# A change to a kernel

A Trainium2 kernel in raw Bass. Each change is traced through the code before it is run; then its result is given, and at the end why.

## The inputs

From the reference program:

~~~python
D_MODEL = 1024
BATCH = 1
SEQ = 128
DEPTH = 2
DEC_BATCH = 1
DEC_SEQ = 256
PAST_LEN = 128
GRID_W = 64
FN_WIDTH = D_MODEL // 4
FN_GROUPS = 4
FN_GROUP_DIM = FN_WIDTH // FN_GROUPS
DA_WIDTH = D_MODEL // 2
DA_HEADS = 4
DA_VDIM = DA_WIDTH // DA_HEADS
DA_HALF = DA_VDIM // 2
HG_WIDTH = D_MODEL // 4
HG_HEADS = 4
HG_DK = HG_WIDTH // HG_HEADS
HG_DV = HG_WIDTH // HG_HEADS
MIX_WIDTH = FN_WIDTH + DA_WIDTH + HG_WIDTH
PROJ_WIDTH = FN_WIDTH + 3 * DA_WIDTH + 5 * HG_WIDTH
CHUNK = 64
Q_BLOCK = 128
ROPE_THETA = 10000.0
N_EXPERTS = 64
TOP_K = 8
N_GROUPS = 8
TOPK_GROUPS = 4
D_EXPERT = 128
D_SHARED = 128
ROUTED_SCALE = 2.5
EPS = 1e-6
kernel_name = "hybrid_fnet_diffattn_hgrn2_moe_dit_step"
_drawn_inputs = setup_inputs
def setup_inputs(seed: int = 0) -> dict:
    key = jax.random.key(seed)
    ks = jax.random.split(key, 26)
    def nrm(k, shape, s):
        return jax.random.normal(k, shape, jnp.float32) * s
    return {
        'x_prompt': nrm(ks[0], (BATCH, SEQ, D_MODEL), 1.0),
        'x_sample': nrm(ks[1], (DEC_BATCH, DEC_SEQ, D_MODEL), 1.0),
        'cache_k': nrm(ks[2], (DEC_BATCH, DEPTH, PAST_LEN, DA_HEADS, 2 * DA_HALF), 1.0),
        'cache_v': nrm(ks[3], (DEC_BATCH, DEPTH, PAST_LEN, DA_HEADS, DA_VDIM), 1.0),
        'state_hgrn': nrm(ks[4], (DEC_BATCH, DEPTH, 2, HG_HEADS, HG_DK, HG_DV), 0.5),
        'c': nrm(ks[5], (DEC_BATCH, D_MODEL), 1.0),
        'c_ctx': nrm(ks[6], (D_MODEL,), 1.0),
        'w_ada': nrm(ks[7], (DEPTH, D_MODEL, 6 * D_MODEL), 0.5 * D_MODEL ** -0.5),
        'b_ada': nrm(ks[8], (DEPTH, 6 * D_MODEL), 0.02),
        'norm_g': 1.0 + nrm(ks[9], (DEPTH, 2, D_MODEL), 0.02),
        'w_in': nrm(ks[10], (DEPTH, D_MODEL, PROJ_WIDTH), D_MODEL ** -0.5),
        'w_fourier': nrm(ks[11], (DEPTH, FN_WIDTH, FN_WIDTH), FN_WIDTH ** -0.5),
        'lambdas': nrm(ks[12], (DEPTH, 4, DA_HALF), 0.1),
        'attn_norm_g': 1.0 + nrm(ks[13], (DEPTH, DA_VDIM), 0.02),
        'lower_bounds': nrm(ks[14], (DEPTH, 2, HG_WIDTH), 1.0),
        'hg_norm_g': 1.0 + nrm(ks[15], (DEPTH, HG_DV), 0.02),
        'w_out': nrm(ks[16], (DEPTH, MIX_WIDTH, D_MODEL), MIX_WIDTH ** -0.5),
        'w_router': nrm(ks[17], (DEPTH, D_MODEL, N_EXPERTS), D_MODEL ** -0.5),
        'router_bias': nrm(ks[18], (DEPTH, N_EXPERTS), 0.01),
        'w_gate': nrm(ks[19], (DEPTH, N_EXPERTS, D_MODEL, D_EXPERT), D_MODEL ** -0.5),
        'w_up': nrm(ks[20], (DEPTH, N_EXPERTS, D_MODEL, D_EXPERT), D_MODEL ** -0.5),
        'w_down': nrm(ks[21], (DEPTH, N_EXPERTS, D_EXPERT, D_MODEL), D_EXPERT ** -0.5),
        'ws_gate': nrm(ks[22], (DEPTH, D_MODEL, D_SHARED), D_MODEL ** -0.5),
        'ws_up': nrm(ks[23], (DEPTH, D_MODEL, D_SHARED), D_MODEL ** -0.5),
        'ws_down': nrm(ks[24], (DEPTH, D_SHARED, D_MODEL), D_SHARED ** -0.5),
        'final_g': 1.0 + nrm(ks[25], (D_MODEL,), 0.02),
    }
def setup_inputs(seed=0):
    import zlib
    import numpy as np
    out = dict(_drawn_inputs(seed))
    spreads = {}
    factors = {'state_hgrn': 5.483, 'hg_norm_g': 2.892, 'final_g': 2.779}
    for name, (base, spread) in spreads.items():
        noise = np.random.default_rng([zlib.crc32(name.encode()), seed]).standard_normal(out[name].shape)
        drawn = base * np.exp(spread * noise) if base else spread * noise
        out[name] = jnp.asarray(drawn.astype(out[name].dtype))
    for name, factor in factors.items():
        out[name] = (out[name] * factor).astype(out[name].dtype)
    return out
~~~

## The kernel

This version passes the check below. Parts that the changes do not touch are left out, as marked.

~~~python
from contextlib import ExitStack
import concourse.bass as bass
from concourse import mybir
F32 = mybir.dt.float32
F32R = mybir.dt.float32r
U8 = mybir.dt.uint8
I32 = mybir.dt.int32
U32 = mybir.dt.uint32
ALU = mybir.AluOpType
ACT = mybir.ActivationFunctionType
AX = mybir.AxisListType
P = 128
# ... lines 13 to 20 left out
NSLOT = 2
# ... lines 22 to 36 left out
    out, at = {}, 0
# ... lines 38 to 41 left out
class Signal:
    def __init__(self, sem, start=0, layer=1):
        self.sem, self.start, self.layer = sem, start, layer
    def at(self, l, n):
        return self.start + l * self.layer + n
class InOrder:
    def __init__(self, eng, sem):
        self.eng, self.sem, self.n = eng, sem, 0
    def after(self, ins):
        self.n += 1
        ins.then_inc(self.sem, 1)
        self.eng.wait_ge(self.sem, self.n)
class Banks:
    def __init__(self, banks, full, empty, depth):
        self.banks, self.full_sem, self.empty_sem = banks, full, empty
# ... lines 57 to 60 left out
    def plan(self, phase, stage, n, bank=None, each=1):
        for i in range(n):
            b = bank[i] if bank is not None else self.turn % 8
            if bank is None:
                self.turn += 1
            self.plan_one(phase, stage, i, b, each)
    def plan_one(self, phase, stage, i, bank, each=1):
# ... lines 68 to 71 left out
    def _at(self, stage, i, more, phase=None):
# ... lines 73 to 75 left out
    def bank_of(self, stage, i=0):
        return self.banks[self.uses[self.phase][stage, i][0]]
    def claim(self, pe, stage, i=0, more=0):
        b, v = self._at(stage, i, more)
        pe.wait_ge(self.empty_sem[b], v + 1)
        return self.banks[b]
    def filled(self, ins, stage, i=0):
        ins.then_inc(self.full_sem[self.uses[self.phase][stage, i][0]], 1)
    def read(self, eng, stage, i=0, more=0, phase=None):
        b, v = self._at(stage, i, more + 1, phase)
        eng.wait_ge(self.full_sem[b], v)
        return self.banks[b]
    def emptied(self, ins, stage, i=0):
        ins.then_inc(self.empty_sem[self.uses[self.phase][stage, i][0]], 1)
    def wait_emptied(self, eng, stage, i=0, more=0):
        b, v = self._at(stage, i, more + 1)
        eng.wait_ge(self.empty_sem[b], v + 1)
def trunk_program(nc, T, CF, CM, y_prompt, y_sample, new_k, new_v, new_state):
    DEPTH, _, _, DH, VD = T["cache_k"].shape[1], 0, 0, T["cache_k"].shape[3], T["cache_k"].shape[4]
    D = T["x_prompt"].shape[2]
    NJ = D // P
    NTILE = (T["x_prompt"].shape[1] + T["x_sample"].shape[1]) // P
    TOK = NTILE * P
    SPAN = (slice(0, P), slice(P, TOK))
    DK = VD // 2
    HH, HK = T["state_hgrn"].shape[3], T["state_hgrn"].shape[4]
    HW = HH * HK
    DA = DH * VD
    FN = T["w_fourier"].shape[1]
# ... lines 105 to 109 left out
    KEYS = TOK + T["cache_k"].shape[2]
    SCALE = DK ** -0.5
    Q0, K0, V0, HQ0, HI0, HB0 = FN, FN + DA, FN + 2 * DA, FN + 3 * DA, FN + 3 * DA + HW, FN + 3 * DA + 3 * HW
    assert PROJ == HB0 + 2 * HW and NTILE == 3 and D == 1024 and E % NSLOT == 0
    ctx = ExitStack()
    with ctx:
# ... lines 116 to 147 left out
        mixT = big[:, :].rearrange("p (j t) -> p j t", j=NJ)
# ... lines 149 to 151 left out
        w_shared = aT[:, :, :, :].rearrange("p d i t -> p (d i t)")
        y_sum = w_shared.rearrange("p (i d) -> p i d", i=NTILE)
        work_at = nc.sbuf_base + -nc.sbuf_base % 32
        work = sb("work", [P, 12 * TOK])
# ... lines 156 to 158 left out
        xT = sb("xT", [P, 2, NJ, P])
        w_lo = [overlay("w_lo0", [P, UNIT], aT_at), overlay("w_lo1", [P, UNIT], xT_at)]
        assert UNIT <= 6 * TOK
        def part(a, b, inner=TOK):
            return work[:, a * TOK:b * TOK].rearrange("p (c t) -> p c t", t=inner)
# ... lines 164 to 185 left out
        w_four = mixer(2, FN)
        w_router = sb("w_router", [P, NJ, E])
        cache_k = mixer(DA)
# ... lines 189 to 196 left out
        qT = mixer(DH, TOK)
        kT = mixer(DH, KEYS)
        val = mixer(NTILE, DA)
        k_rows = mixer(DA)
        rot_t = mixer(2, 256)
# ... lines 202 to 210 left out
        wT = hflat[:, 6 * TOK:8 * TOK].rearrange("p (a t) -> p a t", a=2)
        logf = mixer(NTILE, 2 * HW)
        att = logf
        att_r = sb("att_r", [P, 2, NTILE * DH])
        u_fn = mixer(NTILE, FN)
        ho = u_fn
        four1 = part(0, 4)
        att_sq = part(0, 4, DA)
        zT = part(4, 6)
        hqT = mixer(2, TOK)
        hv = mixer(NTILE, HW)
        gate_o = mixer(NTILE, HW)
        kk = part(6, 10, 2 * HW)
        kkT = hflat[:, 0:4 * TOK].rearrange("p (g t) -> p g t", g=4)
        cum = hflat[:, 4 * TOK:8 * TOK].rearrange("p (g t) -> p g t", g=4)
        qdec = big[:, 2 * TOK:6 * TOK].rearrange("p (g t) -> p g t", g=4)
        kdec = logf[:, :, :].rearrange("p i f -> p (i f)")[:, 0:4 * HW].rearrange("p (g f) -> p g f", g=4)
        diff = part(0, 4)
        inverse = part(2, 4)
        key_side = work[:, 4 * TOK:8 * TOK].rearrange("p (a c t) -> p a c t", a=2, c=2)
        query_side = work[:, 8 * TOK:12 * TOK].rearrange("p (a c t) -> p a c t", a=2, c=2)
        st_out = sb("st_out", [P, 4, HK])
        st_mid = sb("st_mid", [P, 4, HK])
# ... lines 234 to 237 left out
        at = [0]
# ... lines 239 to 280 left out
        def const(name):
            a, b = coff[name]
            return consts[:, a:b]
        ident = const("ident")
        rows_dram = nc.dram_tensor("rows_scratch", (TOK, D), F32, kind="Internal").ap()
        sums_dram = nc.dram_tensor("sums_scratch", (TOK * TOP_K, D), F32, kind="Internal").ap()
        banks = Banks([ctx.enter_context(nc.psum_tensor(f"bank{b}", [P, 512], F32)) for b in range(8)],
                      [sem(f"bank{b}_full") for b in range(8)], [sem(f"bank{b}_empty") for b in range(8)], DEPTH)
        CUTS = len(HALVES)
        NLEV = CUTS + 2
        banks.plan("start", "xT", 2 * NTILE)
        banks.turn = 0
        UNITS = [(t, hd) for t in range(NTILE) for hd in range(DH)]
        NU = len(UNITS)
# ... lines 295 to 303 stand in the diff
                    banks.plan(f"layer{l}", stage, 2)
                for use in range(2 * NTILE * n, 2 * NTILE * (n + 1)):
                    banks.plan_one(f"layer{l}", "lev", use, banks.turn % 8)
                    banks.turn += 1
            for stage, n in (("st", 2), ("ho", 2)):
                banks.plan(f"layer{l}", stage, n)
            ring6 = 0
            for u in range(NU + 3):
                if u < NU:
                    for m in range(2):
                        banks.plan_one(f"layer{l}", "sc", 2 * u + m, ring6 % 6)
                        ring6 += 1
                if 2 <= u < NU + 2:
                    banks.plan_one(f"layer{l}", "wT", u - 2, ring6 % 6)
                    ring6 += 1
                if u >= 3 and UNITS[u - 3][1] == 0:
                    banks.plan_one(f"layer{l}", "o", UNITS[u - 3][0], 6 + UNITS[u - 3][0] % 2)
# ... lines 321 to 341 left out
        params_in = sem("params_in")
        slot_full = [sem(f"slot{s}_full") for s in range(NSLOT)]
        slot_read = sem("slot_read")
        aT_zero = Signal(sem("aT_zero"))
# ... lines 346 to 370 left out
        rope_done = Signal(sem("rope_done"))
        fgate_ready = Signal(sem("fgate_ready"))
        logf_ready = Signal(sem("logf_ready"))
        kk_ready = Signal(sem("kk_ready"))
# ... lines 375 to 408 left out
        def in_cols(l, c0, n):
            return w_in_v[l][:, :, c0:c0 + n]
        def modulation_blocks(l, m):
            return [(f"ada{m}", [(4, 1024, 0, w_ada_v[l][:, 4 * half:4 * half + 4, m * D:(m + 1) * D])]) for half in range(2)]
        fixed = []
        for l in range(DEPTH):
# ... lines 415 to 425 stand in the diff
                blocks.append(("out", [(4, 1024, 0, w_out_v[l][:, 4 * half:4 * half + 4, :])]))
            blocks += modulation_blocks(l, 5)
            assert len(blocks) % NSLOT == 0
            fixed.append(blocks)
        landed, fix_sum = [[] for _ in range(DEPTH)], [[0] * NSLOT for _ in range(DEPTH)]
        for l in range(DEPTH):
            for b, (_, parts) in enumerate(fixed[l]):
                fix_sum[l][b % NSLOT] += 16 * len(parts)
                landed[l].append(fix_sum[l][b % NSLOT])
# ... lines 435 to 439 left out
        total = {kind: len(units) for kind, units in UNITS_BY_KIND.items()}
# ... lines 441 to 478 left out
        NUNIT = 2 * len(split_blocks[0])
# ... lines 480 to 484 left out
        w_used = Signal(sem("w_used"), 0, NUNIT - len(unit_fill))
        w_hi_ready, w_lo_ready = Signal(sem("w_hi_ready"), 0, NUNIT), Signal(sem("w_lo_ready"), 0, NUNIT)
        def unit_used(eng, l, u):
            if u in unit_fill:
                banks.read(eng, *unit_fill[u])
            else:
                eng.wait_ge(w_used.sem, w_used.at(l, sum(1 for k in range(u + 1) if k not in unit_fill)))
# ... lines 492 to 507 left out
        NCONST, NPARAM = 7, 10
# ... lines 509 to 512 left out
        def _(sp):
# ... lines 514 to 517 left out
            sp.dma_start(cond[:, 0, :], T["c_ctx"].rearrange("(p j) -> p j", j=NJ)).then_inc(consts_in, 16)
# ... lines 519 to 521 left out
            for l in range(DEPTH):
                banks.enter("layer", l)
                for b, (_, parts) in enumerate(fixed[l]):
                    slot_released(sp, l, b)
                    for j, n, at, src in parts:
                        dst = ring[:, b % NSLOT, at:at + j * n].rearrange("p (j n) -> p j n", j=j)
                        sp.dma_start(dst, src).then_inc(slot_full[b % NSLOT], 16)
                def load_owner(i, w):
                    dst, full, _ = load_slot(i)
                    sources = (w_gate_all, w_up_all, w_down_all)
                    if w < E:
                        e = sp.value_load(owner_i[0:1, w:w + 1], min_val=0, max_val=E - 1)
                        for k, src in enumerate(sources):
                            sp.dma_start(dst[:, k * D:(k + 1) * D], src[bass.ds(e + l * E, 1)].rearrange("o p n -> (o p) n")).then_inc(full, 16)
# ... lines 536 to 563 left out
        def _(pool):
# ... lines 565 to 576 left out
            for l in range(DEPTH):
                pool.wait_ge(x_ready.sem, x_ready.at(l, 0))
                for dst, src in (
# ... lines 580 to 584 left out
                    (w_four[:, :, :], T["w_fourier"][l].rearrange("(c p) n -> p c n", p=P)),
                    (w_router[:, :, :], T["w_router"][l].rearrange("(p j) e -> p j e", j=NJ)),
                    (cache_k[:, :], T["cache_k"][0][l].rearrange("t h d -> t (h d)")),
                    (cache_v[:, :], T["cache_v"][0][l].rearrange("t h d -> t (h d)")),
                    (state0[:, :, :], T["state_hgrn"][0][l].rearrange("d (a b) k v -> (b k) (d a) v", b=2)),
# ... lines 590 to 599 stand in the diff
                pool.dma_start(new_state[0][l].rearrange("d (a b) k v -> (b k) (d a) v", b=2), st_out[:, :, :])\
                    .then_inc(results_out, 16)
                banks.read(pool, "ho", 1)
                for i, src in enumerate((T["ws_gate"][l].rearrange("(p j) f -> p (j f)", j=NJ),
                                         T["ws_up"][l].rearrange("(p j) f -> p (j f)", j=NJ), T["ws_down"][l])):
                    pool.dma_start(w_shared[:, i * D:(i + 1) * D], src).then_inc(shared_in, 16)
# ... lines 606 to 630 left out
        def _(pe):
            mm = nc.tensor.matmul
            tr = nc.tensor.transpose
# ... lines 634 to 651 left out
            for l in range(DEPTH):
# ... lines 653 to 675 left out
                def modulation_turned(m):
                    for c in range(2):
                        banks.wait_emptied(pe, f"ada{m}", c)
                    for half in range(2):
                        bk = banks.claim(pe, f"modT{m}", half)
                        for j in range(4):
                            last = tr(bk[:, j * P:(j + 1) * P], mod_rows[:, m % 2, 4 * half + j:D:NJ], ident)
                        banks.filled(last, f"modT{m}", half)
# ... lines 684 to 686 left out
                if l == 0:
                    modulation_turned(0)
                    modulation_product(1)
# ... lines 690 to 696 stand in the diff
                        for i in range(n):
                            if k == 0:
                                banks.claim(pe, stage, i)
# ... lines 700 to 714 stand in the diff
                        for t in range(NTILE):
                            if k == 0:
                                banks.claim(pe, stage, t)
                            bk = banks.bank_of(stage, t)
# ... lines 719 to 724 stand in the diff
                                banks.filled(last, stage, t)
                        if k < len(units) - 1:
# ... lines 727 to 739 stand in the diff
                    last = tr(bk[:, i * P:(i + 1) * P], kT[:, i, 0:P], ident)
                banks.filled(last, "k_rows")
                bk = banks.claim(pe, "ckT")
                pe.wait_ge(params_in, l * (16 * NPARAM) + 16 * NPARAM)
# ... lines 744 to 756 stand in the diff
                        banks.wait_emptied(pe, "fn", 0)
                        mm(bk[:, 0:P], u_fn[:, 0, c * P:(c + 1) * P], const(cc), start=True, stop=True)
                        for t in range(2):
                            banks.wait_emptied(pe, "fn", 1 + t)
                            last = mm(bk[:, P:TOK], u_fn[:, 1 + t, c * P:(c + 1) * P], const(cl)[:, t * 256:(t + 1) * 256],
                                      start=(t == 0), stop=(t == 1))
                        banks.filled(last, "four1", 2 * c + k)
                for c in range(2):
                    bk = banks.claim(pe, "zT", c)
                    for k, name in enumerate(("c_chan", "s_chan")):
                        banks.wait_emptied(pe, "four1", 2 * c + k)
                        last = mm(bk[:, 0:TOK], const(name), four1[:, 2 * c + k, :], start=(k == 0), stop=(k == 1))
                    banks.filled(last, "zT", c)
                for c in range(2):
                    bk = banks.claim(pe, "fnT", c)
                    for k in range(2):
# ... lines 773 to 797 stand in the diff
                        modulation_turned(2)
                    if n == 2:
                        modulation_product(3)
                    if n == 3:
                        modulation_turned(3)
                    ka, qa = key_side[:, n % 2, :, :], query_side[:, n % 2, :, :]
                    pe.wait_ge(pair_ready.sem, pair_ready.at(l, n + 1))
                    for t in range(NTILE):
                        for odd in range(2):
                            use = (n * NTILE + t) * 2 + odd
                            bk = banks.claim(pe, "lev", use)
                            r = slice(HK * odd, HK * (odd + 1))
                            for c in range(2):
                                last = mm(bk[:, c * P:(c + 1) * P], ka[r, c, t * P:(t + 1) * P],
                                          qa[r, c, t * P:(t + 1) * P], start=True, stop=True)
                            banks.filled(last, "lev", use)
                pe.wait_ge(kdec_ready.sem, kdec_ready.at(l, 1))
                for i, tiles in enumerate(((0, 0), (1, 2))):
                    bk = banks.claim(pe, "st", i)
                    for d, t in enumerate(tiles):
                        for a in range(2):
                            last = mm(bk[:, (2 * d + a) * P:(2 * d + a + 1) * P], kdec[:, 2 * i + d, a * P:(a + 1) * P],
# ... lines 820 to 824 left out
                for odd in range(2):
                    bk = banks.claim(pe, "ho", odd)
                    r = slice(HK * odd, HK * (odd + 1))
                    for t in range(NTILE):
                        for c in range(2):
# ... lines 830 to 833 left out
                            if t > 0:
                                for d in range(2):
                                    src = state0 if (t == 1) == (d == 0) else st_mid
# ... lines 837 to 839 left out
                pe.wait_ge(rope_done.sem, rope_done.at(l, 1))
                banks.wait_emptied(pe, "ckT")
# ... lines 842 to 884 left out
                for c in range(2):
                    banks.wait_emptied(pe, "fnT", c)
# ... lines 887 to 1058 left out
        def _(act_e):
# ... lines 1060 to 1063 left out
            af(scond[:, :, :], cond[:, :, :].rearrange("p s j -> p j s"), ACT.Silu).then_inc(scond_ready, 1)
            act_e.wait_ge(scond_ready, 1)
            act_e.wait_ge(lb_diff, 1)
            af(kk[:, 1:3, :], kk[:, 1:3, :], ACT.Exp).then_inc(lb_exp, 1)
# ... lines 1068 to 1080 left out
            for l in range(DEPTH):
                banks.enter("layer", l)
                def split(units):
                    for u in units:
                        if u >= 2:
                            unit_used(act_e, l, u - 2)
                        block_in(act_e, l, split_blocks[l][u // 2])
                        af(w_hi[u % 2][:, :], unit_src(l, u), ACT.Copy).then_inc(w_hi_ready.sem, 1)
# ... lines 1089 to 1092 left out
                def h_high(nth):
                    late_modulated(nth, 0, 0)
                    for j in range(NJ):
# ... lines 1096 to 1099 left out
                        af(h_hi[:, j, :], h[:, j, :], ACT.Copy).then_inc(h_hi_ready.sem, 1)
# ... lines 1101 to 1103 left out
                else:
                    split(range(0, 2))
                root_of_mean("ms1")
                if l == 0:
                    rows_of_modulation(l, 1)
                    split(range(0, 1))
                h_high(1)
                split(range(1 if l == 0 else 2, 4))
                def heads_out(stage, dst):
# ... lines 1113 to 1135 stand in the diff
                    af(kk[:, t, HW:2 * HW], bk[:, 0:HW], ACT.Sigmoid, scale=-1.0)
# ... lines 1137 to 1157 stand in the diff
                for g in range(4):
                    bk = banks.read(act_e, "cum", g)
                    banks.emptied(af(cum[:, g, :], bk[:, 0:TOK], ACT.Copy), "cum", g)
                banks.read(act_e, "past", 1)
                for i in range(2):
                    bk = banks.read(act_e, "past", i)
                    banks.emptied(af(kdec[:, 2 * i:2 * i + 2, :], bk[:, :], ACT.Exp), "past", i)
                for g in range(4):
                    banks.wait_emptied(act_e, "cum", g)
# ... lines 1167 to 1172 stand in the diff
                    if n == 4:
                        rows_of_modulation(l, 3)
                    act_e.wait_ge(diff_ready.sem, diff_ready.at(l, n + 1))
                    if n < CUTS:
                        w = HALVES[n]
                        for d in range(2):
                            dv = flat(diff[:, 2 * d:2 * d + 2, :]).rearrange("p (b w) -> p b w", w=2 * w)
                            early, late = (-1.0, 1.0) if d == 0 else (1.0, -1.0)
                            af(dv[:, :, 0:w], dv[:, :, 0:w], ACT.Exp, scale=early)
                            last = af(dv[:, :, w:2 * w], dv[:, :, w:2 * w], ACT.Exp, scale=late)
                    else:
                        after(af(inverse, diff[:, 0:2, :], ACT.Exp, scale=-1.0))
                        last = af(diff[:, 0:2, :], diff[:, 0:2, :], ACT.Exp)
                    last.then_inc(fac_ready.sem, 1)
                for odd in range(2):
                    bk = banks.read(act_e, "ho", odd)
                    src = bk[:, 0:6 * HK].rearrange("p (i a d) -> p i a d", i=NTILE, a=2)
                    of_heads = lambda ap: ap.rearrange("p i (a b d) -> p i a b d", a=2, b=2)[:, :, :, odd, :]
                    af(of_heads(ho[:, :, :]), src, ACT.Copy)
                    banks.emptied(af(of_heads(ho_sq), src, ACT.Square), "ho", odd)
                for u in range(NU + 3):
                    if u < NU:
                        nk = P if UNITS[u][0] == 0 else KEYS - P
# ... lines 1196 to 1213 left out
                af(ho_r[:, 1, :], ho_r[:, 0, :], ACT.Sqrt, bias=eps_t[:, :], scale=1.0 / HK).then_inc(roots_ready.sem, 1)
# ... lines 1215 to 1249 left out
                for n in range(NUNITS):
# ... lines 1251 to 1253 left out
                    af(sil[:, n % 2, :], bk[:, 0:P], ACT.Silu).then_inc(sil_ready.sem, 1)
# ... lines 1255 to 1279 left out
        def _(dve):
            tt, ts, stt = nc.vector.tensor_tensor, nc.vector.tensor_scalar, nc.vector.scalar_tensor_tensor
            copy, red = nc.vector.tensor_copy, nc.vector.tensor_reduce
# ... lines 1283 to 1291 left out
            copy(scond_wide[:, :, 0:2], scond[:, :, :]).then_inc(scond_spread, 1)
            after(tt(kk[:, 0, :], lb_all[:, 0, :], lb_all[:, 1, :], ALU.max))
            tt(kk[:, 1:3, :], lb_all[:, :, :], kk[:, 0, :].unsqueeze(1).broadcast_to([P, 2, 2 * HW]), ALU.subtract).then_inc(lb_diff, 1)
# ... lines 1295 to 1320 left out
            def modulated(l, nth, m):
                for j in range(NJ):
                    dve.wait_ge(h_scaled.sem, h_scaled.at(l, 2 * (nth - 1) + j // 4 + 1))
                    ts(h[:, j, SPAN[0]], h[:, j, SPAN[0]], gain[:, j, 0:1], mod[:, m, j, 0:1], ALU.mult, ALU.add).then_inc(h_ready.sem, 1)
            def low_units(l, units):
                for u in units:
                    dve.wait_ge(w_hi_ready.sem, w_hi_ready.at(l, u + 1))
                    low_part(w_lo[u % 2][:, :], unit_src(l, u), w_hi[u % 2][:, :]).then_inc(w_lo_ready.sem, 1)
# ... lines 1329 to 1338 left out
            for l in range(DEPTH):
# ... lines 1340 to 1351 left out
                if l == 0:
                    low_units(l, range(0, 1))
# ... lines 1354 to 1356 left out
                low_units(l, range(1 if l == 0 else 2, 4))
                dve.wait_ge(params_in, l * (16 * NPARAM) + 16 * NPARAM)
# ... lines 1359 to 1393 stand in the diff
                        last = tt(kdec[:, 2 * i + d, :], kdec[:, 2 * i + d, :], kk[:, t, d * HW:(d + 1) * HW], ALU.mult)
                last.then_inc(kdec_ready.sem, 1)
                dve.wait_ge(ecum_ready.sem, ecum_ready.at(l, 1))
                copy(edge[:, 0:2], qdec[:, 0:2, 2 * P - 1])
                after(copy(edge[:, 2:4], qdec[:, 2:4, 2 * P]))
                qd = qdec[:, :, :].rearrange("p (d c) t -> p d (c t)", d=2)
                tt(qd, qd, hqT[:, :, :].rearrange("p c t -> p (c t)").unsqueeze(1).broadcast_to([P, 2, 2 * TOK]), ALU.mult)\
# ... lines 1401 to 1413 left out
                def less_middle(n):
                    w = HALVES[n] if n < CUTS else BASE // 2
                    blocks = lambda ap: flat(ap).rearrange("p (b w) -> p b w", w=2 * w)
# ... lines 1417 to 1423 left out
                for n in range(NLEV):
# ... lines 1425 to 1441 left out
                    if n == 0:
                        dve.wait_ge(aT_zero.sem, aT_zero.at(l, 1))
# ... lines 1444 to 1463 left out
                for u in range(NU + 1):
                    if u < NU:
# ... lines 1466 to 1470 left out
                        ts(ntop[:, u % 2, :], top[:, u % 2, :], -SCALE, None, ALU.mult).then_inc(ntop_ready.sem, 1)
# ... lines 1472 to 1546 left out
                ts(is_less[0:E, :], key_row[0:E, :], key_col[0:E, :], None, ALU.is_lt).then_inc(less_ready.sem, 1)
# ... lines 1548 to 1609 left out
                ts(token_table[:, :], row_table[:, :], 3, None, ALU.logical_shift_right).then_inc(tokens_ready.sem, 1)
# ... lines 1611 to 1687 left out
def shape_constants(depth):
# ... lines 1689 to 1692 left out
    rot = np.zeros((P, P))
# ... lines 1694 to 1724 left out
def kernel(**inputs):
# ... lines 1726 to 1730 left out
    depth, past, heads, kd = arrays["cache_k"].shape[1:]
    arrays["const_f"], arrays["const_m"], arrays["lam_init"] = shape_constants(depth)
    T = {name: nc.dram_tensor("in_" + name, a.shape, mybir.dt.from_np(a.dtype), kind="ExternalInput").ap()
# ... lines 1734 to 1742 left out
~~~

## The check

Each version is built for the chip and then run in the instruction-level simulator with its race detector on. The run must end, and the outputs must be finite and agree with the reference within bounds. A version can fail by a data race, a semaphore race, a deadlock, NaN or inf, wrong values, a read of memory that it has not written, or a refusal by the build. The simulator fills memory that was never written with NaN and refuses most reads of bytes that still belong to an earlier tile.

## Change 1, to the kernel above

~~~diff
--- before.py
+++ after.py
@@ -295,9 +295,9 @@
         for l in range(DEPTH):
             before_h = (("ada0", 2), ("ms1", 1), ("modT0", 2), ("ada1", 2), ("modT1", 2)) if l == 0 else (("ms1", 1),)
             for stage, n in before_h + (
-                             ("q", DH), ("k", DH), ("v", NTILE), ("fn", NTILE), ("hq", 2),
-                             ("hif", NTILE), ("hbg", NTILE), ("k_rows", 1), ("ckT", 1), ("rotq", 2), ("rotk", 2),
-                             ("four1", 4), ("zT", 2), ("fnT", 2), ("kkT", 4), ("cum", 4), ("past", 2), ("ada2", 2)):
+                             ("hif", NTILE), ("hbg", NTILE), ("fn", NTILE), ("hq", 2), ("q", DH), ("k", DH), ("rotq", 2), ("v", NTILE),
+                             ("rotk", 2), ("kkT", 4), ("cum", 4), ("past", 2), ("k_rows", 1), ("ckT", 1),
+                             ("four1", 4), ("zT", 2), ("fnT", 2), ("ada2", 2)):
                 banks.plan(f"layer{l}", stage, n)
             for n in range(NLEV):
                 for stage in {1: ("modT2",), 2: ("ada3",), 3: ("modT3",)}.get(n, ()):
@@ -415,11 +415,11 @@
             blocks = []
             for m in range(2):
                 blocks += modulation_blocks(l, m)
+            blocks.append(("hif", [(NJ, 512, 0, in_cols(l, HI0, 512))]))
+            blocks.append(("hbg", [(NJ, 512, 0, in_cols(l, HB0, 512))]))
+            blocks.append(("fn+hq", [(NJ, 256, 0, in_cols(l, 0, 256)), (NJ, 256, 2048, in_cols(l, HQ0, 256))]))
             for name, c0 in (("q", Q0), ("k", K0), ("v", V0)):
                 blocks.append((name, [(NJ, 512, 0, in_cols(l, c0, 512))]))
-            blocks.append(("fn+hq", [(NJ, 256, 0, in_cols(l, 0, 256)), (NJ, 256, 2048, in_cols(l, HQ0, 256))]))
-            blocks.append(("hif", [(NJ, 512, 0, in_cols(l, HI0, 512))]))
-            blocks.append(("hbg", [(NJ, 512, 0, in_cols(l, HB0, 512))]))
             for m in (2, 3, 4):
                 blocks += modulation_blocks(l, m)
             for half in range(2):
@@ -590,10 +590,10 @@
                 ):
                     pool.dma_start(dst, src).then_inc(params_in, 16)
                 banks.enter("layer", l)
+                unit_used(pool, l, NUNIT - 2)
+                nc.gpsimd.memset(w_shared, 0.0).then_inc(aT_zero.sem, 1)
                 banks.wait_emptied(pool, "v", 0)
                 pool.dma_start(new_v[0][l].rearrange("t h d -> t (h d)"), val[:, 0, :]).then_inc(results_out, 16)
-                unit_used(pool, l, NUNIT - 2)
-                nc.gpsimd.memset(w_shared, 0.0).then_inc(aT_zero.sem, 1)
                 banks.wait_emptied(pool, "k_rows")
                 pool.dma_start(new_k[0][l].rearrange("t h d -> t (h d)"), k_rows[:, :]).then_inc(results_out, 16)
                 banks.wait_emptied(pool, "st", 0)
@@ -690,7 +690,7 @@
                     modulation_turned(1)
                 def h_in(j):
                     pe.wait_ge(h_lo_ready.sem, h_lo_ready.at(l, j + 1))
-                def feature_major(stage, n, units, first=False):
+                def feature_major(stage, n, units):
                     per = NJ // len(units)
                     for k, u in enumerate(units):
                         w = [part[:, :].rearrange("p (j n) -> p j n", j=per) for part in unit_in(u)]
@@ -700,15 +700,13 @@
                             bk = banks.bank_of(stage, i)
                             for jj in range(per):
                                 j = k * per + jj
-                                if first and i == 0:
-                                    h_in(j)
                                 last = split_product(bk[:, 0:TOK], [w[0][:, jj, i * P:(i + 1) * P], w[1][:, jj, i * P:(i + 1) * P]],
                                                      [h_hi[:, j, :], h_lo[:, j, :]], j == 0, j == NJ - 1)
                             if k == len(units) - 1:
                                 banks.filled(last, stage, i)
                         if k < len(units) - 1:
                             last.then_inc(w_used.sem, 1)
-                def token_major(stage, n, units):
+                def token_major(stage, n, units, first=False):
                     per = NJ // len(units)
                     for k, u in enumerate(units):
                         w = [part[:, :].rearrange("p (j n) -> p j n", j=per) for part in unit_in(u)]
@@ -719,6 +717,8 @@
                             cols = slice(t * P, (t + 1) * P)
                             for jj in range(per):
                                 j = k * per + jj
+                                if first and t == 0:
+                                    h_in(j)
                                 last = split_product(bk[:, 0:n], [h_hi[:, j, cols], h_lo[:, j, cols]],
                                                      [w[0][:, jj, :], w[1][:, jj, :]], j == 0, j == NJ - 1)
                             if k == len(units) - 1:
@@ -727,13 +727,41 @@
                             last.then_inc(w_used.sem, 1)
                 def units_of(name):
                     return [unit_of(name), unit_of(name, 0, 1)]
-                feature_major("q", DH, units_of("q"), first=True)
-                feature_major("k", DH, units_of("k"))
-                token_major("v", DA, units_of("v"))
+                def rotated(stage, src, name):
+                    for i in range(2):
+                        bk = banks.claim(pe, stage, i)
+                        for a in range(2):
+                            banks.wait_emptied(pe, name, 2 * i + a)
+                            last = mm(bk[:, a * 256:(a + 1) * 256], const("rot"), src[:, 2 * i + a, P:TOK], start=True, stop=True)
+                        banks.filled(last, stage, i)
+                token_major("hif", 2 * HW, units_of("hif"), first=True)
+                token_major("hbg", 2 * HW, units_of("hbg"))
                 token_major("fn", FN, units_of("fn+hq")[0:1])
                 feature_major("hq", 2, units_of("fn+hq")[1:2])
-                token_major("hif", 2 * HW, units_of("hif"))
-                token_major("hbg", 2 * HW, units_of("hbg"))
+                feature_major("q", DH, units_of("q"))
+                feature_major("k", DH, units_of("k"))
+                rotated("rotq", qT, "q")
+                token_major("v", DA, units_of("v"))
+                rotated("rotk", kT, "k")
+                pe.wait_ge(kk_ready.sem, kk_ready.at(l, 1))
+                for g in range(4):
+                    bk = banks.claim(pe, "kkT", g)
+                    for t in range(NTILE):
+                        last = tr(bk[:, t * P:(t + 1) * P], kk[:, t, g * P:(g + 1) * P], ident)
+                    banks.filled(last, "kkT", g)
+                pe.wait_ge(logf_ready.sem, logf_ready.at(l, 1))
+                for g in range(4):
+                    bk = banks.claim(pe, "cum", g)
+                    for t in range(NTILE):
+                        last = mm(bk[:, t * P:(t + 1) * P], logf[:, t, g * P:(g + 1) * P], const("tri_f" if g < 2 else "tri_b"),
+                                  start=True, stop=True)
+                    banks.filled(last, "cum", g)
+                for i, tiles in enumerate(((0, 0), (1, 2))):
+                    bk = banks.claim(pe, "past", i)
+                    for d, t in enumerate(tiles):
+                        last = mm(bk[:, d * HW:(d + 1) * HW], const("past_f" if d == 0 else "past_b"),
+                                  logf[:, t, d * HW:(d + 1) * HW], start=True, stop=True)
+                    banks.filled(last, "past", i)
                 bk = banks.claim(pe, "k_rows")
                 for i in range(DH):
                     banks.wait_emptied(pe, "k", i)
@@ -744,13 +772,6 @@
                 for i in range(DH):
                     last = tr(bk[:, i * P:(i + 1) * P], cache_k[:, i * P:(i + 1) * P], ident)
                 banks.filled(last, "ckT")
-                for stage, src in (("rotq", qT), ("rotk", kT)):
-                    for i in range(2):
-                        bk = banks.claim(pe, stage, i)
-                        for a in range(2):
-                            banks.wait_emptied(pe, "q" if src is qT else "k", 2 * i + a)
-                            last = mm(bk[:, a * 256:(a + 1) * 256], const("rot"), src[:, 2 * i + a, P:TOK], start=True, stop=True)
-                        banks.filled(last, stage, i)
                 for c in range(2):
                     for k, (cc, cl) in enumerate((("c_ctx", "c_lat"), ("s_ctx", "s_lat"))):
                         bk = banks.claim(pe, "four1", 2 * c + k)
@@ -773,25 +794,6 @@
                         banks.wait_emptied(pe, "zT", k)
                         last = mm(bk[:, 0:TOK], w_four[:, k, c * P:(c + 1) * P], zT[:, k, :], start=(k == 0), stop=(k == 1))
                     banks.filled(last, "fnT", c)
-                pe.wait_ge(kk_ready.sem, kk_ready.at(l, 1))
-                for g in range(4):
-                    bk = banks.claim(pe, "kkT", g)
-                    for t in range(NTILE):
-                        last = tr(bk[:, t * P:(t + 1) * P], kk[:, t, g * P:(g + 1) * P], ident)
-                    banks.filled(last, "kkT", g)
-                pe.wait_ge(logf_ready.sem, logf_ready.at(l, 1))
-                for g in range(4):
-                    bk = banks.claim(pe, "cum", g)
-                    for t in range(NTILE):
-                        last = mm(bk[:, t * P:(t + 1) * P], logf[:, t, g * P:(g + 1) * P], const("tri_f" if g < 2 else "tri_b"),
-                                  start=True, stop=True)
-                    banks.filled(last, "cum", g)
-                for i, tiles in enumerate(((0, 0), (1, 2))):
-                    bk = banks.claim(pe, "past", i)
-                    for d, t in enumerate(tiles):
-                        last = mm(bk[:, d * HW:(d + 1) * HW], const("past_f" if d == 0 else "past_b"),
-                                  logf[:, t, d * HW:(d + 1) * HW], start=True, stop=True)
-                    banks.filled(last, "past", i)
                 modulation_product(2)
                 for n in range(NLEV):
                     if n == 1:
@@ -1113,23 +1115,12 @@
                     for i in range(DH):
                         bk = banks.read(act_e, stage, i)
                         banks.emptied(af(dst[:, i, 0:TOK], bk[:, 0:TOK], ACT.Copy), stage, i)
-                heads_out("q", qT)
-                split(range(4, 6))
-                heads_out("k", kT)
-                split(range(6, 9))
-                for t in range(NTILE):
-                    bk = banks.read(act_e, "fn", t)
-                    banks.emptied(af(u_fn[:, t, :], bk[:, 0:FN], ACT.Copy), "fn", t)
-                split(range(9, 10))
-                for i in range(2):
-                    bk = banks.read(act_e, "hq", i)
-                    banks.emptied(af(hqT[:, i, :], bk[:, 0:TOK], ACT.Silu), "hq", i)
-                split(range(10, NUNIT))
                 for t in range(NTILE):
                     bk = banks.read(act_e, "hif", t)
                     af(hv[:, t, :], bk[:, 0:HW], ACT.Copy)
                     af(logf[:, t, 0:HW], bk[:, HW:2 * HW], ACT.Sigmoid)
                     banks.emptied(af(kk[:, t, 0:HW], bk[:, HW:2 * HW], ACT.Sigmoid, scale=-1.0), "hif", t)
+                split(range(4, 6))
                 for t in range(NTILE):
                     bk = banks.read(act_e, "hbg", t)
                     af(logf[:, t, HW:2 * HW], bk[:, 0:HW], ACT.Sigmoid)
@@ -1137,21 +1128,20 @@
                 for t in range(NTILE):
                     bk = banks.read(act_e, "hbg", t)
                     banks.emptied(af(gate_o[:, t, :], bk[:, HW:2 * HW], ACT.Silu), "hbg", t)
-                bk = banks.read(act_e, "k_rows")
-                banks.emptied(af(k_rows[:, :], bk[:, :], ACT.Copy), "k_rows")
-                bk = banks.read(act_e, "ckT")
-                banks.emptied(af(kT[:, :, TOK:KEYS], bk[:, :].rearrange("p (a t) -> p a t", a=DH), ACT.Copy), "ckT")
+                split(range(6, 7))
+                for t in range(NTILE):
+                    bk = banks.read(act_e, "fn", t)
+                    banks.emptied(af(u_fn[:, t, :], bk[:, 0:FN], ACT.Copy), "fn", t)
+                split(range(7, 8))
+                for i in range(2):
+                    bk = banks.read(act_e, "hq", i)
+                    banks.emptied(af(hqT[:, i, :], bk[:, 0:TOK], ACT.Silu), "hq", i)
+                split(range(8, 10))
+                heads_out("q", qT)
                 act_e.wait_ge(fgate_ready.sem, fgate_ready.at(l, 1))
                 af(logf[:, :, :], logf[:, :, :], ACT.Ln).then_inc(logf_ready.sem, 1)
-                for i in range(4):
-                    bk = banks.read(act_e, "four1", i)
-                    banks.emptied(af(four1[:, i, :], bk[:, 0:TOK], ACT.Copy), "four1", i)
-                for c in range(2):
-                    bk = banks.read(act_e, "zT", c)
-                    banks.emptied(af(zT[:, c, :], bk[:, 0:TOK], ACT.Copy), "zT", c)
-                for c in range(2):
-                    bk = banks.read(act_e, "fnT", c)
-                    banks.emptied(af(mixT[:, c, :], bk[:, 0:TOK], ACT.Copy), "fnT", c)
+                split(range(10, NUNIT))
+                heads_out("k", kT)
                 for g in range(4):
                     bk = banks.read(act_e, "kkT", g)
                     banks.emptied(af(kkT[:, g, :], bk[:, 0:TOK], ACT.Copy), "kkT", g)
@@ -1167,6 +1157,19 @@
                 af(qdec[:, :, :], cum[:, :, :], ACT.Exp).then_inc(ecum_ready.sem, 1)
                 act_e.wait_ge(lam_sum.sem, lam_sum.at(l, 1))
                 af(lam_s[:, :], lam_s[:, :], ACT.Exp).then_inc(lam_exp.sem, 1)
+                bk = banks.read(act_e, "k_rows")
+                banks.emptied(af(k_rows[:, :], bk[:, :], ACT.Copy), "k_rows")
+                bk = banks.read(act_e, "ckT")
+                banks.emptied(af(kT[:, :, TOK:KEYS], bk[:, :].rearrange("p (a t) -> p a t", a=DH), ACT.Copy), "ckT")
+                for i in range(4):
+                    bk = banks.read(act_e, "four1", i)
+                    banks.emptied(af(four1[:, i, :], bk[:, 0:TOK], ACT.Copy), "four1", i)
+                for c in range(2):
+                    bk = banks.read(act_e, "zT", c)
+                    banks.emptied(af(zT[:, c, :], bk[:, 0:TOK], ACT.Copy), "zT", c)
+                for c in range(2):
+                    bk = banks.read(act_e, "fnT", c)
+                    banks.emptied(af(mixT[:, c, :], bk[:, 0:TOK], ACT.Copy), "fnT", c)
                 for n in range(NLEV):
                     if n == 2:
                         rows_of_modulation(l, 2)
@@ -1359,35 +1362,36 @@
                 after(tt(lam_p[:, :, :], lambdas[:, 0:4:2, :], lambdas[:, 1:4:2, :], ALU.mult))
                 red(lam_s[:, :], lam_p[:, :, :], AX.X, ALU.add).then_inc(lam_sum.sem, 1)
                 after(ts(attn_g[:, :], attn_g[:, :], lam_init[:, 1:2], None, ALU.mult))
-                low_units(l, range(4, 8))
-                for t in range(NTILE):
-                    bk = banks.read(dve, "v", t)
-                    banks.emptied(copy(val[:, t, :], bk[:, :]), "v", t)
-                low_units(l, range(8, NUNIT))
-                for i in range(2):
-                    banks.wait_emptied(dve, "hq", i)
-                after(ts(hqT[:, :, :], hqT[:, :, :], HK ** -0.5, None, ALU.mult))
+                low_units(l, range(4, 7))
                 for t in range(NTILE):
                     banks.wait_emptied(dve, "hif", t)
                     banks.wait_emptied(dve, "hbg", t)
                 over_tiles = lambda ap: ap.unsqueeze(1).broadcast_to([P, NTILE, 2 * HW])
                 after(tt(logf[:, :, :], logf[:, :, :], over_tiles(om[:, :]), ALU.mult))
                 after(tt(logf[:, :, :], logf[:, :, :], over_tiles(lb[:, :]), ALU.add))
+                low_units(l, range(7, 8))
                 ts(logf[:, :, :], logf[:, :, :], LOG_DECAY_FLOOR, None, ALU.max).then_inc(fgate_ready.sem, 1)
                 tt(kk[:, :, :], kk[:, :, :], over_tiles(om[:, :]), ALU.mult).then_inc(kk_ready.sem, 1)
+                low_units(l, range(8, 9))
+                for i in range(2):
+                    banks.wait_emptied(dve, "hq", i)
+                after(ts(hqT[:, :, :], hqT[:, :, :], HK ** -0.5, None, ALU.mult))
+                low_units(l, range(9, NUNIT))
                 over_heads = lambda ap: ap.unsqueeze(1).broadcast_to([P, 2, TOK - P])
-                for stage, dst in (("rotq", qT), ("rotk", kT)):
-                    for i in range(2):
-                        heads = dst[:, 2 * i:2 * i + 2, P:TOK]
-                        bk = banks.read(dve, stage, i)
-                        banks.emptied(tt(rot_t[:, :, :], bk[:, :].rearrange("p (a t) -> p a t", a=2), over_heads(const("sin")), ALU.mult), stage, i)
-                        after(tt(heads, heads, over_heads(const("cos")), ALU.mult))
-                        banks.wait_emptied(dve, stage, i)
-                        last = tt(heads, heads, rot_t[:, :, :], ALU.add)
-                        if stage == "rotk" and i == 1:
-                            last.then_inc(rope_done.sem, 1)
-                        else:
-                            after(last)
+                def rotated(stage, dst, i):
+                    heads = dst[:, 2 * i:2 * i + 2, P:TOK]
+                    bk = banks.read(dve, stage, i)
+                    banks.emptied(tt(rot_t[:, :, :], bk[:, :].rearrange("p (a t) -> p a t", a=2), over_heads(const("sin")), ALU.mult), stage, i)
+                    after(tt(heads, heads, over_heads(const("cos")), ALU.mult))
+                    banks.wait_emptied(dve, stage, i)
+                    return tt(heads, heads, rot_t[:, :, :], ALU.add)
+                for i in range(2):
+                    after(rotated("rotq", qT, i))
+                for t in range(NTILE):
+                    bk = banks.read(dve, "v", t)
+                    banks.emptied(copy(val[:, t, :], bk[:, :]), "v", t)
+                after(rotated("rotk", kT, 0))
+                rotated("rotk", kT, 1).then_inc(rope_done.sem, 1)
                 for i, tiles in enumerate(((0, 0), (1, 2))):
                     banks.wait_emptied(dve, "past", i)
                     for d, t in enumerate(tiles):
~~~

### Trace

1. Hunks in order.
   - Plan: the per-layer PSUM order becomes hif, hbg, fn, hq, q, k, rotq, v, rotk, kkT, cum, past, k_rows, ckT, four1, zT, fnT, ada2.
   - Blocks: hif, hbg and fn+hq move ahead of q, k, v (ring slots, `slot_full` sums).
   - Pool: the `aT_zero` memset moves before the `new_v` store.
   - PE: `first` moves to `token_major`; a new `rotated`; the stages are reordered; the kkT/cum/past block moves.
   - ScalarE: evacuations and `split` ranges are reordered; k_rows, ckT, four1, zT, fnT go after `ecum_ready` and `lam_exp`.
   - VectorE: `low_units` ranges, gate arithmetic, hqT scaling, rope and val copies are reordered.

2. Plan against PE issue. Relative indices: hif 0-2, hbg 3-5, fn 6-8, hq 9-10, q 11-14, k 15-18, rotq 19-20, v 21-23, rotk 24-25, kkT 26-29, cum 30-33, past 34-35, k_rows 36, ckT 37, four1 38-41, zT 42-43, fnT 44-45, ada2 46-47. The PE issues exactly these, with `modulation_product(2)` last. The number of uses is unchanged, so later turns keep their banks.

3. Units. Two per block: hif 0-1, hbg 2-3, fn 4, hq 5, q 6-7, k 8-9, v 10-11, `NUNIT` 12. Non-final units (0, 2, 6, 8, 10) increment `w_used`; that is five, as before (0, 2, 4, 8, 10). Whether `unit_fill` is built by name stands in left-out lines; `unit_of(name, 0, 1)` points to lookup by name.

4. Does the first product wait for each h_lo slice? hif, k=0, t=0 calls `h_in(0..3)`; k=1, t=0 calls `h_in(4..7)`. Tiles t=1,2 follow on the same in-order PE. Covered.

5. Cycle among PE, ScalarE and VectorE, early part. `split` of 2 waits unit 0, which needs `w_lo` 0 and h_lo; VectorE supplies both before `low_units(1 or 2..4)`. `split(4,6)` waits units 2 and 3, that is hbg, whose low parts come from that same call. fn 8 claims the bank of hif 0, emptied by ScalarE before `split(4,6)`. Unit 6 waits the fn fill, which needs low unit 4, done by VectorE first. Nothing circular so far.

6. Middle part. VectorE `low_units(4,7)` ends at unit 6, and ScalarE writes that after the hbg evacuation, which needs nothing from VectorE beyond units 2-3. Unit 7 waits the hq fill, needing low 5. The fgate `max` follows low 7; ScalarE waits `fgate_ready` after q evacuation, and q needs lows 6 and 7, both ahead of the fgate. Unit 9 waits q filled; unit 10 waits unit 8 used, needing low 8; unit 11 waits k filled, needing low 9, which VectorE reaches after hq was emptied. All advance.

7. Last part. rotq 19-20 takes the banks of q 0-1; v 21-23 takes those of q 2-3 and k 0; ScalarE empties k after `split(10,12)`, which waits for k filled. kkT 26-29 takes k 3, rotq, v 0; VectorE does rotq, then v, then rotk, the PE's order. cum 30-33 takes v 1-2 and rotk. past takes kkT 0-1, k_rows and ckT take kkT 2-3, four1 takes cum, zT takes past, fnT takes k_rows and ckT. ScalarE empties in that order; its `lam_sum` wait is met early in VectorE. No deadlock.

8. Rope scratch. Each `rotated` ends in `after(...)` except the last, which increments `rope_done`. The next write of `rot_t` waits through `after`. The cos product on `heads` follows `banks.read`, so the PE has read that pair. k_rows reads kT columns 0:P and ckT writes TOK onward, disjoint from P:TOK.

9. Memset of `w_shared`. `unit_used(pool, l, 10)` waits for the first v unit, the last even one, hence the last reader of `w_lo[0]`, which lies at `aT_at`. `banks.enter` still precedes it. The stores on `results_out` keep their order.

10. Gate path. VectorE waits hif and hbg emptied before touching logf; the hbg `emptied` sits on the Silu, issued after the sigmoids. `after` orders the product with om and the sum with lb before `max`. Ln follows `fgate_ready`; kkT transposes follow `kk_ready`. Reads of kk by kdec come after its own product, with a PSUM wait between.

11. Overlays written while products still run. kk (work 6-10 TOK), logf, hv and gate_o were previously written by hif evacuation while hbg products could still read `h_hi`, `h_lo` and `w_hi`; those cannot share bytes with a program clean under the detector. u_fn and hqT likewise were written with hif and hbg pending. kkT, cum and qdec are still written after the PE passed v. four1 and zT (0-6 TOK) also come after v.

12. The removed implication: `diff = part(0, 4)` and `four1 = part(0, 4)` are the same bytes. Before, four1 and zT preceded cum and past on the PE, so VectorE waiting for past emptied had also the zT reads of four1 behind it. Now past and `ecum_ready` precede ScalarE's four1 writes. Does VectorE write `diff` in `less_middle(0)` before zT has read four1? The printed waits ahead of it are past, `ecum_ready` and its own `after` waits; none covers four1. Lines 1401-1413 and 1417-1423 are left out, and a wait on zT or fnT there would close this. This stays open.

13. key_side covers zT (4-6 TOK) and half of kk. If VectorE writes it after `fac_ready` for n=0, ScalarE has by then emptied fnT, so zT is read out; that write stands in left-out lines. ScalarE's `inverse` write to part(2,4) follows its own fnT evacuation. mixT columns 0-1 are big 0-2 TOK, apart from qdec at 2-6.

14. Parameters. w_four in fnT comes after the PE's `params_in` wait at ckT, still ahead of four1. VectorE waits `params_in` before `lambdas` and `lam_init` are used. The ring: fn+hq changes slot, and `landed` and `fix_sum` are computed from the list.

15. Weighing. Bank order, units and waits all close, so no deadlock is expected. The riskiest access is VectorE's first `diff` write against four1: if no left-out wait on zT or fnT stands before `less_middle(0)`, a data race comes first. The reorder is otherwise consistent on every engine, and a buffer-reuse wait at that place is about as likely as not. The forecast leans narrowly to a pass, with the race as the main alternative.

Verdict before the run: it passes the check (chance of passing: 55 in 100).

### Result

The version failed with a data race.

~~~text
RaceCondition: Single-core race (core 0)
WRITE(work) without proper synchronization with prior op WRITE(work) which is Activation instruction #90, but this WRITE is only synchronized with Activation instructions through #86.
Prior Instruction I-13967 : ACT Activation wait:S[bank7_full]>=6 out=[dt.float32@work_set:[[4608, 128], [1, 384]]] in=[dt.float32@bank7_set:[[512, 128], [1, 384]], 0, 1, 0] func=ActivationFunctionType.Copy  update:S[bank7_empty]++1
Current Instruction I-15674 : DVE TensorTensor out=[dt.float32@work_set:[[4608, 128], [1, 768]]] in=[dt.float32@h_set+1536:[[3072, 128], [1, 768]], dt.float32@h_set+1599:[[3072, 128], [128, 6], [0, 128]]] op=AluOpType.subtract 
~~~

## Trying a fix

Step 12 found this fault: I-13967, ACT #90, writes `four1[:, 0, :]`; I-15674, VectorE's 768-column subtract from `cum`, overwrites it through `diff`, ordered only through #86. Waiting for `fnT` emptied before `less_middle` also covers PE's `zT` reads under `key_side`, step 13.

~~~diff
--- before.py
+++ after.py
@@ -1416,4 +1416,6 @@
                                                             bk[:, 0:2 * P].rearrange("p (a t) -> p a t", a=2))
                             banks.emptied(ins, "lev", use)
+                for c in range(2):
+                    banks.wait_emptied(dve, "fnT", c)
                 def less_middle(n):
                     w = HALVES[n] if n < CUTS else BASE // 2
~~~

An emptied fnT bank follows ScalarE's four1 and zT writes and the PE's products that read them, so both overlays are free. ScalarE reaches fnT needing only the early lam_sum from VectorE after past, and the PE's modulation and level work comes later, so no cycle appears. No semaphore count changes. A second lost ordering in left-out level, attention or next-layer lines remains the main risk, but a pass is likely. Chance of passing: 84 in 100.

The patched version passed the check.

The run confirms that order behind fnT closes the reported race; the patched version was not run on a chip. The patch cures the fault and keeps the reorder. It holds VectorE's level work until the whole four1, zT and fnT chain is evacuated; the overlap with the reads and writes of `four1` was the race itself, and only the overlap with the rest of the chain is given up beyond that. A wait for zT emptied would cover the `diff` bytes alone; `key_side` would then rest on left-out lines. That the subtract stands in `less_middle` is likely, a guess at such lines too.

## Why change 1 failed

The rule behind the message: when two engines touch the same bytes and at least one of them writes, synchronization must order the two accesses. Here both write. Before the change ScalarE evacuated four1, zT and fnT ahead of cum and the `qdec` Exp, so VectorE's wait on `ecum_ready` carried their order too. Afterwards they follow that signal.

A chip could be harmed: the Trainium skill, in "Trainium Architecture — The Big Picture", says engines run in parallel and unsynced access is a real hazard. A late Copy could overwrite decay differences, or `diff` could destroy four1 before zT's product reads it (not run).

The trace in hindsight. Step 12 left the lost order open, and step 15 weighed a saving wait "on zT or fnT" as "about as likely as not". That weighing was wrong. The diff adds no VectorE wait for four1, zT or fnT, and the passing kernel needed none, so there was little reason to expect one in the left-out lines. ScalarE reaches `act_e.wait_ge(diff_ready.sem, ...)` only after fnT, but that wait does not hold VectorE's first `diff` write. The forecast should have been a failure by a data race.

Step 11 says that hif evacuation wrote kk, logf, hv and gate_o. The printed lines write gate_o from hbg (`banks.read(act_e, "hbg", t)`, then the Silu), and the columns `HW:2 * HW` of logf and kk from hbg too, so its argument from hif does not cover gate_o or those columns. No run reports a fault there. Step 13 rested on an assumed `fac_ready` wait, which the runs neither confirm nor refute: in the patched version the fnT wait comes first. The bank distances of step 7 recount correctly: four1 38-41 takes cum 30-33, zT 42-43 takes past, fnT 44-45 takes k_rows and ckT.

To carry over. When evacuations move behind a signal on an in-order engine, list every buffer they write or free, and look for another engine that reuses those bytes after that same signal; if no other wait, kept or added, orders that reuse, expect a race. Where the lines that could hold such a wait are left out, ask whether the version before the change needed it.
